# A change to a kernel

A Trainium2 kernel in raw Bass. Each change is traced through the code before it is run; then its result is given, and at the end why.

## The inputs

From the reference program:

~~~python
D_MODEL = 1024
BATCH = 1
SEQ = 256
DEPTH = 2
MIX_WIDTH = D_MODEL
ATTN_HEADS = 8
HEAD_DIM = 64
ATTN_WIDTH = ATTN_HEADS * HEAD_DIM
DILATED_PATTERNS = ((128, 1), (512, 4), (2048, 16))
QUERY_BLOCK = 128
ROPE_THETA = 500000.0
ROPE_DIM = HEAD_DIM // 4
POOL_WINDOWS = (2, 4, 8, 16)
POOL_GROUPS = len(POOL_WINDOWS)
POOL_WIDTH = MIX_WIDTH - ATTN_WIDTH
POOL_GROUP_DIM = POOL_WIDTH // POOL_GROUPS
AB_IN_WIDTH = 3 * ATTN_WIDTH + POOL_WIDTH
SGU_CHUNK = 128
SGU_GROUPS = 8
SGU_WIDTH = MIX_WIDTH
SGU_GROUP_DIM = SGU_WIDTH // SGU_GROUPS
PEER_HEADS = 8
PEER_N_KEYS = 128
PEER_EXPERTS = PEER_N_KEYS * PEER_N_KEYS
PEER_TOPK = 16
PEER_QUERY_DIM = 256
PEER_HALF_DIM = PEER_QUERY_DIM // 2
PEER_TOKEN_BLOCK = 512
N_EVEN = (DEPTH + 1) // 2
N_ODD = DEPTH // 2
RMS_EPS = 1e-6
NEG_INF = -1e30
kernel_name = "hybrid_dilated_pool_sgu_peer_encoder"
_drawn_inputs = setup_inputs
def setup_inputs(seed: int = 0) -> dict:
    key = jax.random.key(seed)
    ks = jax.random.split(key, 20)
    f32 = jnp.float32
    def nrm(k, shape, scale):
        return jax.random.normal(k, shape, f32) * scale
    return {
        "x": nrm(ks[0], (BATCH, SEQ, D_MODEL), 1.0),
        "norm_mix": 1.0 + nrm(ks[1], (DEPTH, D_MODEL), 0.02),
        "norm_ffn": 1.0 + nrm(ks[2], (DEPTH, D_MODEL), 0.02),
        "norm_final": 1.0 + nrm(ks[3], (D_MODEL,), 0.02),
        "ab_w_in": nrm(ks[4], (N_EVEN, D_MODEL, AB_IN_WIDTH), D_MODEL ** -0.5),
        "ab_w_out": nrm(ks[5], (N_EVEN, MIX_WIDTH, D_MODEL), MIX_WIDTH ** -0.5),
        "pool_w": nrm(ks[6], (N_EVEN, POOL_GROUPS, POOL_GROUP_DIM, POOL_GROUP_DIM), POOL_GROUP_DIM ** -0.5),
        "pool_scale": 1.0 + nrm(ks[7], (N_EVEN, POOL_WIDTH), 0.02),
        "c_w_in": nrm(ks[8], (N_ODD, D_MODEL, 2 * SGU_WIDTH), D_MODEL ** -0.5),
        "c_norm": 1.0 + nrm(ks[9], (N_ODD, SGU_WIDTH), 0.02),
        "c_w_s": nrm(ks[10], (N_ODD, SGU_GROUPS, SGU_CHUNK, SGU_CHUNK), SGU_CHUNK ** -0.5),
        "c_b_s": 1.0 + nrm(ks[11], (N_ODD, SGU_GROUPS, SGU_CHUNK), 0.02),
        "c_w_out": nrm(ks[12], (N_ODD, SGU_WIDTH, D_MODEL), SGU_WIDTH ** -0.5),
        "peer_w_q": nrm(ks[13], (DEPTH, D_MODEL, PEER_HEADS * PEER_QUERY_DIM), D_MODEL ** -0.5),
        "peer_sub_keys": nrm(ks[14], (DEPTH, PEER_HEADS, 2, PEER_N_KEYS, PEER_HALF_DIM), PEER_HALF_DIM ** -0.5),
        "peer_w_down": nrm(ks[15], (DEPTH, PEER_EXPERTS, D_MODEL), D_MODEL ** -0.5),
        "peer_w_up": nrm(ks[16], (DEPTH, PEER_EXPERTS, D_MODEL), PEER_HEADS ** -0.5),
    }
def setup_inputs(seed=0):
    import zlib
    import numpy as np
    out = dict(_drawn_inputs(seed))
    spreads = {}
    factors = {}
    for name, (base, spread) in spreads.items():
        noise = np.random.default_rng([zlib.crc32(name.encode()), seed]).standard_normal(out[name].shape)
        drawn = base * np.exp(spread * noise) if base else spread * noise
        out[name] = __import__('jax').numpy.asarray(drawn.astype(out[name].dtype))
    for name, factor in factors.items():
        out[name] = (out[name] * factor).astype(out[name].dtype)
    return out
~~~

## The kernel

This version passes the check below. Parts that the changes do not touch are left out, as marked.

~~~python
from contextlib import ExitStack
import numpy as np
import concourse.bass as bass
from concourse import mybir
F32 = mybir.dt.float32
F32R = mybir.dt.float32r
I32 = mybir.dt.int32
U32 = mybir.dt.uint32
ALU = mybir.AluOpType
ACT = mybir.ActivationFunctionType
AX = mybir.AxisListType
P = 128
LAYERS = 2
SEQ = 256
TILES = SEQ // P
DM = 1024
DC = DM // P
PROJ = 2048
NB = PROJ // 512
EPS = 1e-6
HALF = DM // 2
QUARTERS = 4
HEADS = 8
HD = 64
ROT = HD // 8
WINDOWS = (2, 4, 8, 16)
# ... lines 27 to 29 left out
HALVES = 2 * RH
KEYS = 128
# ... lines 32 to 35 left out
BLOCKS = KEYS
RAW = 4
WHI = 4
WLO = 2
TOK = 4
SPARSE = 64
MORE = 32
DENSE_FROM = SPARSE + MORE
DENSE = SEQ - DENSE_FROM
PARTS = P // MORE
PICKS = RH * TOPK // 2
# ... lines 47 to 53 left out
POOL_TOK = TOK // 2
IN_BLOCKS, OUT_BLOCKS, Q_BLOCKS = 16, 8, 16
MIX_BLOCKS = IN_BLOCKS + OUT_BLOCKS + Q_BLOCKS
Q_FROM = IN_BLOCKS + OUT_BLOCKS
UP_FROM = MIX_BLOCKS + BLOCKS
LAYER = UP_FROM + BLOCKS
# ... lines 60 to 65 left out
G_FROM = 80
DOWN_BANKS = (0, 1, 4)
SLOTS = len(DOWN_BANKS)
G_TO = G_FROM + TGROUPS
ONES_FROM, ROWS_AT, ONES = 12, 8, 432
# ... lines 71 to 87 left out
    filled, last, uses = [0] * RING, [None] * RING, []
# ... lines 89 to 93 left out
        last[slot] = n
    return uses
UP_RAW = 16
UP_CYCLES = (BLOCKS - UP_RAW) // UP_RAW
LAST_FROM, TURNED = BLOCKS - UP_RAW // 2, 4
# ... lines 99 to 104 stand in the diff
WS_AT = 2048
CN_AT = 3072
BS_AT = 4096
POOLM_AT = 4608
POOLED_AT = 6656
POOLW_AT = 7680
LN_AT = 8192
ROT_AT = 8704
QT_AT = 9216
PROJ_AT = 16384
# ... lines 115 to 118 left out
HN_AT = 30720
GF_AT = 13312
# ... lines 121 to 136 left out
def build_trunk(nc, x_d, gam_d, gfin_d, tab_d, ident_d, iota_d, lncount_d, poolm_d, poolw_d,
                pscale_d, wm_d, ws_d, bs_d, cnorm_d, subk_d, wd_d, wu_d, gff_d, sel_d, rows_d, out_d):
    ctx = ExitStack()
    with ctx:
        def sb(name, shape, dt):
            return ctx.enter_context(nc.sbuf_tensor(name, shape, dt))
        def sem(name):
            return ctx.enter_context(nc.semaphore(name))
        arena = sb("arena", [P, BLOCKS * SEQ], F32)
        xs = sb("xs", [P, TILES, DM], F32)
        ret = sb("ret", [P, DC * SEQ], F32)
        oh_buf = sb("oh_buf", [P, 2 * TOK * P], F32)
        with nc.sbuf_tensor("hT_hi", [P, DC * SEQ], F32R) as hT_hi:
# ... lines 150 to 152 left out
        with nc.sbuf_tensor("hT_lo", [P, DC * SEQ], F32R) as hT_lo:
# ... lines 154 to 156 left out
        with nc.sbuf_tensor("w_hi", [P, WHI * DM], F32R) as w_hi:
            pass
        w_raw = sb("w_raw", [P, WHI, DM], F32)
        with nc.sbuf_tensor("w_lo", [P, WLO, DM], F32R) as w_lo:
            pass
        low_rows = sb("low_rows", [P, WLO, DM], F32)
        ident = sb("ident", [P, P], F32)
        iota = sb("iota", [P, P], F32)
        gam = sb("gam", [P, 2 * LAYERS, DC], F32)
        pscale = sb("pscale", [P, len(WINDOWS)], F32)
# ... lines 167 to 175 left out
        sel = sb("sel", [P, 4 * P + PARTS], F32)
        ps = ctx.enter_context(nc.psum_tensor("ps", [P, 8, 512], F32))
# ... lines 178 to 185 left out
        H = at(0, BLOCKS, DENSE)
        rot = at(ROT_AT, 4, 2 * HEADS, ROT)
        proj = at(PROJ_AT, TILES, PROJ)
        u_sb = at(PROJ_AT, TILES, DM)
# ... lines 190 to 194 left out
        poolm = at(POOLM_AT, TILES, len(WINDOWS), SEQ)
        pooledT = at(POOLED_AT, len(WINDOWS), SEQ)
# ... lines 197 to 202 left out
        hn = at(HN_AT, TILES, DM)
        qT = at(QT_AT, HALVES, SEQ)
        subk = at(SUBK_AT, HALVES, KEYS)
# ... lines 206 to 212 left out
        lncount = at(LN_AT, TILES * SEQ)
        poolw = at(POOLW_AT, len(WINDOWS), P)
        gff = at(GF_AT, DM)
# ... lines 216 to 243 left out
        hh = hT_hi[:, :].rearrange("p (c t) -> p c t", t=SEQ)
        hl = hT_lo[:, :].rearrange("p (c t) -> p c t", t=SEQ)
        whs = w_hi[:, :].rearrange("p (s n) -> p s n", s=WHI)
# ... lines 247 to 259 left out
        consts_loaded, tabs_loaded = sem("consts_loaded"), sem("tabs_loaded")
        pool_tabs_loaded = sem("pool_tabs_loaded")
        subk_loaded = sem("subk_loaded")
        sgu_loaded, gfin_loaded = sem("sgu_loaded"), sem("gfin_loaded")
        raw_full = [sem(f"raw_full{s}") for s in range(RAW)]
        down_full = [sem(f"down_full{s}") for s in range(WHI)]
        up_full = {j: sem(f"up_full{j}") for j in range(UP_RAW) if j not in range(8, 8 + RAW)}
        out_stored = sem("out_stored")
        sumsq_done, total_done, std_done, rinv_done = (
# ... lines 269 to 275 stand in the diff
        pool_psum, pooled_sb, poolmix_psum = sem("pool_psum"), sem("pooled_sb"), sem("poolmix_psum")
        rot_done, qkT_psum, qkT_sb = sem("rot_done"), sem("qkT_psum"), sem("qkT_sb")
        s_psum, nmax_done, exp_done, p_done = sem("s_psum"), sem("nmax_done"), sem("exp_done"), sem("p_done")
        pT_psum, pT_sb, pv_psum = sem("pT_psum"), sem("pT_sb"), sem("pv_psum")
        vn_done, sgu_psum, gated_done = sem("vn_done"), sem("sgu_psum"), sem("gated_done")
        gT_psum = sem("gT_psum")
# ... lines 282 to 284 left out
        whi_done, wlo_pool, w_used = sem("whi_done"), sem("wlo_pool"), sem("w_used")
        h_done, h_psum, hmul_done = sem("h_done"), sem("h_psum"), sem("hmul_done")
        gff_loaded, hng_done, h_rows_psum = sem("gff_loaded"), sem("hng_done"), sem("h_rows_psum")
# ... lines 288 to 300 left out
        def blocks(eng, body, first, last, slots=RAW):
            with eng.Fori(first // slots, last // slots) as i:
                for j in range(slots):
                    body(i * slots + j, j)
# ... lines 305 to 323 left out
        def _(sp):
            for l in range(LAYERS):
                def load(src, row, used, count, s):
                    sp.wait_ge(used, count)
                    sp.dma_start(raw[:, s, :], src[l, bass.ds(row, 1)].rearrange("b p n -> p (b n)")
                                 ).then_inc(raw_full[s], 16)
                if l == 0:
                    for s in range(RAW):
                        if s in (0, 2):
# ... lines 333 to 341 stand in the diff
                    sp.dma_start(iota[:, :], iota_d).then_inc(tabs_loaded, 16)
# ... lines 343 to 367 stand in the diff
                        sp.dma_start(raw[:, j, :], row).then_inc(raw_full[j], 16)
                    else:
                        sp.dma_start(down_raw[j], row).then_inc(down_full[j - RAW], 16)
                for j in range(RAW):
                    sp.wait_ge(wlo_pool, (l + 1) * MIX_BLOCKS - RAW + 1 + j)
                    load_down(j, j)
                for j in range(RAW, DOWN_RAW):
                    sp.wait_ge(w_used, l * LAYER + MIX_BLOCKS - WHI + 1 + j - RAW)
                    load_down(j, j)
                sp.wait_ge(hng_done, l + 1)
                sp.wait_ge(w_used, l * LAYER + MIX_BLOCKS)
                for i in range(PARTS):
                    sp.dma_start(more_rows[i * MORE:(i + 1) * MORE, :],
                                 gff[SPARSE:DENSE_FROM, :]).then_inc(more_rows_sb, 16)
                def load_down_again(b, j):
                    sp.wait_ge(w_used, l * LAYER + MIX_BLOCKS + b - DOWN_RAW + 1)
# ... lines 384 to 401 left out
                def load_first(j):
                    sp.wait_ge(w_used, l * LAYER + UP_FROM - UP_RAW + j + 1)
# ... lines 404 to 413 left out
                def load_up_again(b, j):
                    if j % 2 == 0:
                        sp.wait_ge(w_used, l * LAYER + UP_FROM + b - UP_RAW + 1)
                        load_up(b, j)
                blocks(sp, load_up_again, UP_RAW, UP_RAW * UP_CYCLES, UP_RAW)
                for j in range(UP_RAW // 2):
                    load_up_again(UP_RAW * UP_CYCLES + j, j)
                if l + 1 < LAYERS:
                    for s in range(RAW):
                        sp.wait_ge(w_used, (l + 1) * LAYER - 3 * UP_RAW // 2 + s + 1)
                        sp.dma_start(raw[:, s, :], wm_d[l + 1, s]).then_inc(raw_full[s], 16)
                else:
                    sp.wait_ge(w_used, l * LAYER + UP_FROM + SMALL_FREE_AT)
                    sp.dma_start(cnorm, gfin_d).then_inc(gfin_loaded, 16)
# ... lines 428 to 435 stand in the diff
                else:
                    sp.wait_ge(hn_done, QUARTERS * LAYERS + k + 1)
                sp.dma_start(out_d[:, t, ks], hn[:, t, ks]).then_inc(out_stored, 16)
            sp.wait_ge(out_stored, 16 * QUARTERS)
        @block.gpsimd
        def _(pool):
            for l in range(LAYERS):
                def low_part(b, s, first=False):
                    n = b + l * LAYER
                    pool.wait_ge(whi_done, b + 1 + l * MIX_BLOCKS)
                    if b < WLO and l:
                        pool.wait_ge(w_used, n - UP_RAW // 2 + 1)
                    elif not first:
                        pool.wait_ge(w_used, n - WLO + 1)
                    nc.gpsimd.tensor_tensor(w_lo[:, s % WLO, :], raw[:, s, :],
                                            whs[:, s].bitcast(F32), ALU.subtract).then_inc(wlo_pool, 1)
# ... lines 452 to 495 left out
            for k in range(2):
                ks = slice(k * HALF, (k + 1) * HALF)
                pool.wait_ge(x_ready, 8 * LAYERS - 4 + TILES * (k + 1))
# ... lines 499 to 501 left out
        def _(act):
            norms, primes = [0], [0]
            def prime(func):
                if primes[0]:
                    act.wait_ge(prime_done, primes[0])
                nc.scalar.activation(primed[:, :], ident[:, 0:1], func).then_inc(prime_done, 1)
                primes[0] += 1
            def norm_stats(src, junk, ready, base, order=((0, 0), (0, 1), (1, 0), (1, 1))):
                norms[0] += 1
                for i, (t, k) in enumerate(order):
                    ks = slice(k * HALF, (k + 1) * HALF)
                    if ready is not None:
                        act.wait_ge(ready, base + i + 1)
                    nc.scalar.activation(junk[:, t, ks], src[:, t, ks], ACT.Square,
                                         accum_out=sumsq[:, k, t:t + 1]).then_inc(sumsq_done, 1)
                act.wait_ge(total_done, norms[0])
                nc.scalar.activation(std[:, :], total[:, :], ACT.Sqrt).then_inc(std_done, 1)
            def high_part(n, s, first=False, less=0, after_up=False):
                act.wait_ge(raw_full[s], (n - s) * (16 // RAW) + 16 - less)
                if after_up:
                    act.wait_ge(w_used, n - UP_RAW - WHI + 1)
                elif not first:
                    act.wait_ge(w_used, n - WHI + 1)
                nc.scalar.activation(whs[:, s], raw[:, s, :], ACT.Copy).then_inc(whi_done, 1)
            def up_loads_short(l):
# ... lines 527 to 544 stand in the diff
                def high(b):
                    high_part(b + l * LAYER, b % RAW, less=up_loads_short(l))
                for b in range(4, 8):
                    high(b)
                prime(ACT.Sqrt)
                norm_stats(xs, hn, None, 0)
# ... lines 551 to 561 stand in the diff
                            o = f * DM + k * 512
                            nc.scalar.activation(proj[:, t, o:o + 512], src, ACT.Copy,
                                                 scale=rinv[:, 0, t:t + 1]).then_inc(proj_sb, 1)
                        else:
                            dst = (u_sb if f else v_sb)[:, t, k * 512:(k + 1) * 512]
                            nc.scalar.activation(dst, src, ACT.Gelu_apprx_tanh,
                                                 scale=rinv[:, 0, t:t + 1]).then_inc(proj_sb, 1)
                for b in range(8, 12):
                    high(b)
                if l == 0:
# ... lines 572 to 577 left out
                    def take_probsT(h):
                        act.wait_ge(pT_psum, h + 1)
                        nc.scalar.activation(probsT[:, h, :], ps[:, h % 4, :], ACT.Copy).then_inc(pT_sb, 1)
# ... lines 581 to 586 left out
                    for h in range(1, 4):
                        exponents(h)
                    high(16)
                    take_projection(1)
# ... lines 591 to 604 stand in the diff
                    exponents(7)
                    take_probsT(2)
                    for b in range(18, 20):
                        high(b)
# ... lines 609 to 612 left out
                    take_probsT(HEADS - 1)
                    high(22)
                    high(23)
                    for j in range(HEADS // 2):
                        act.wait_ge(pv_psum, j + 1)
                        nc.scalar.activation(hh[:, j, :], ps[:, j, 0:SEQ], ACT.Copy).then_inc(hh_done, 1)
                else:
# ... lines 620 to 623 left out
                    norm_stats(v_sb, vn, proj_sb, 8 * l)
                    for b in range(13, 16):
                        high(b)
                    prime(ACT.Gelu_apprx_tanh)
                    for b in range(16, 19):
# ... lines 629 to 643 stand in the diff
                        if i % 4 < 3:
                            act.wait_ge(q_summed, 6 * l + 3 * f + i % 4 + 1)
                        else:
                            act.wait_ge(w_used, l * LAYER + Q_FROM + (f + 1) * DC)
                        nc.scalar.activation(qT[:, 2 * i:2 * i + 2, :],
                                             ps[:, i, :].rearrange("p (c t) -> p c t", t=SEQ),
                                             ACT.Copy).then_inc(qT_sb, 1)
                high(Q_FROM + 4)
                for b in range(Q_FROM + 5, Q_FROM + 12):
                    high(b)
                    if b < Q_FROM + 9:
                        act.wait_ge(hng_done, l + 1)
                        act.wait_ge(normed_psum, (DC // 2) * (l + 1))
                        for c in (2 * (b - Q_FROM - 5), 2 * (b - Q_FROM - 5) + 1):
                            o = c % 2 * SEQ + DENSE_FROM
                            nc.scalar.activation(hT[:, c, :], ps[:, 4 + c // 2, o:o + DENSE], ACT.Copy,
                                                 scale=gam[:, 2 * l + 1, c:c + 1]).then_inc(hT_done, 1)
# ... lines 661 to 664 left out
                for i in range(8):
                    act.wait_ge(sc_psum, 8 * l + i + 1)
                    nc.scalar.activation(scores[i // 4][:, i % 4 * 512:(i % 4 + 1) * 512], ps[:, i, :], ACT.Copy,
                                         scale=rinv[:, 2, i // 4:i // 4 + 1]).then_inc(sc_sb, 1)
                def take_hidden(b):
                    act.wait_ge(w_used, b + 1 + l * LAYER + MIX_BLOCKS)
                    nc.scalar.activation(block_of(b), down_psum(b % SLOTS), ACT.Gelu_apprx_tanh).then_inc(h_done, 1)
                def activate_hidden(b):
                    act.wait_ge(w_used, b + 1 + l * LAYER + MIX_BLOCKS)
                    part = down_psum(b % SLOTS)
                    nc.scalar.activation(part, part, ACT.Gelu_apprx_tanh).then_inc(h_psum, 1)
                def write_ones(i):
# ... lines 677 to 679 left out
                    first = G_FROM * DENSE + i * ONES
# ... lines 681 to 684 left out
                def take_picks(i):
                    act.wait_ge(pair_found, PIECES * l + i + 1)
                    for half in range(2):
                        here, size = slice(half * SPARSE, (half + 1) * SPARSE), PICKS // PIECES
                        first = half * PICKS + i * size
# ... lines 690 to 701 left out
                def finish_one_hots(g):
# ... lines 703 to 712 left out
                    for k in range(POOL_TOK, TOK):
                        t = token_of(g) + k
                        nc.scalar.activation(oh1g[:, g % 2, k, :], oh1g[:, g % 2, k, :], ACT.Copy,
                                             scale=gT[:, t:t + 1]).then_inc(oh1_act, 1)
# ... lines 717 to 761 left out
                def load_up_between(b, j):
                    if j % 2:
                        act.wait_ge(w_used, l * LAYER + UP_FROM + b - UP_RAW + 1)
# ... lines 765 to 769 left out
                act.wait_ge(w_used, l * LAYER + UP_FROM + UPT_FREE_AT)
                nc.scalar.activation(upT[:, :, 0:DENSE_FROM],
                                     ident[:, 0:1].unsqueeze(1).to_broadcast([P, DC, DENSE_FROM]), ACT.Copy,
                                     scale=0.0).then_inc(upT_zero, 1)
                if l + 1 < LAYERS:
                    for s in range(RAW):
                        high_part((l + 1) * LAYER + s, s, less=up_loads_short(l + 1), after_up=True)
                for g, chunks in enumerate(UP_BANKS):
                    act.wait_ge(up_summed, l * len(UP_BANKS) + g + 1)
                    nc.scalar.activation(upT[:, chunks[0]:chunks[-1] + 1, DENSE_FROM:], up_psum(g),
                                         ACT.Copy).then_inc(upT_done, 1)
            act.wait_ge(row_used, LAYERS * GATHERS)
            norm_stats(xs, vn, x_ready, 8 * LAYERS - 4, order=((1, 0), (0, 0), (1, 1), (0, 1)))
            act.wait_ge(rinv_done, norms[0])
            for k in range(2):
# ... lines 785 to 800 stand in the diff
                pe.wait_ge(whi_done, b + 1 + l * MIX_BLOCKS)
            def low_ready(b, l):
                pe.wait_ge(wlo_pool, b + 1 + l * MIX_BLOCKS)
            def products(part, c, w, t, banks, start=False, stop=False):
                for k in range(2):
                    last = mm(ps[:, banks + 2 * t + k, :], part[:, c, t * P:(t + 1) * P],
                              w[:, k * HALF:(k + 1) * HALF], start, stop)
                return last
            def tokens_times_block(operand_low, low, c, s, banks, first):
                for t in range(TILES):
                    products(hh, c, whs[:, s], t, banks, start=first)
                pe.wait_ge(*operand_low)
                for t in range(TILES):
                    products(hl, c, whs[:, s], t, banks)
                pe.wait_ge(*low)
# ... lines 816 to 834 stand in the diff
                    operand_low, low = (hl_done, 3 * DC * l + operand), (wlo_pool, b + 1 + l * MIX_BLOCKS)
# ... lines 836 to 842 stand in the diff
                        if l == 0:
                            pe.wait_ge(x_loaded[k], 16)
                        else:
                            pe.wait_ge(x_ready, 8 * l - TILES * (1 - k))
                        transpose_half(xs, far, hT_psum, k)
                    if l == 0:
                        if b == TURN_QK:
                            pe.wait_ge(rot_done, TILES)
                            transpose_tokens(proj, 0, qkT_psum)
                        elif b in SCORE_BEFORE:
# ... lines 853 to 862 left out
                    elif b == MIX_BEFORE:
                        pe.wait_ge(sgu_loaded, 48)
                        pe.wait_ge(proj_sb, 12)
# ... lines 866 to 877 left out
                if l == 0:
                    def transpose_probs(h):
                        pe.wait_ge(p_done, TILES * (h + 1))
                        if h < 4:
                            pe.wait_ge(nmax_done, h + 5)
                        else:
                            pe.wait_ge(pT_sb, h - 3)
                        for k in range(TILES):
                            for t in range(TILES):
                                o = k * SEQ + t * P
                                last = nc.tensor.transpose(ps[:, h % 4, o:o + P],
# ... lines 889 to 914 stand in the diff
                        for h in (2 * j, 2 * j + 1):
                            r = slice(h % 2 * HD, (h % 2 + 1) * HD)
                            for k in range(TILES):
                                v = proj[:, k, 2 * 512 + h * HD:2 * 512 + (h + 1) * HD]
                                last = mm(ps[r, j, 0:SEQ], v, probsT[:, h, k * SEQ:(k + 1) * SEQ],
                                          k == 0, k == TILES - 1)
                        last.then_inc(pv_psum, 1)
                    for j in range(HEADS // 2):
# ... lines 923 to 936 stand in the diff
                    pe.wait_ge(hh_done, operand)
# ... lines 938 to 944 stand in the diff
                    if b == DC:
                        pe.wait_ge(hT_done, DC * (l + 1))
                    s = b % RAW
                    def queries(m):
                        return ps[:, 4 * f + m // 2, m % 2 * SEQ:(m % 2 + 1) * SEQ], slice(m * P, (m + 1) * P)
                    def add(m, w, part, start=False, stop=False):
                        out, ms = queries(m)
                        return mm(out, w[:, ms], part[:, c, :], start and m % 2 == 0, stop, shared=True)
                    w = w_lo[:, s % WLO]
                    if c == DC - 1:
                        low_ready(Q_FROM + b, l)
                        for m in range(8):
# ... lines 957 to 959 left out
                            if m % 2:
                                last.then_inc(w_used if m == 7 else q_summed, 1)
# ... lines 962 to 1090 left out
        def _(dve):
# ... lines 1092 to 1098 left out
            def norm_scale(kind):
# ... lines 1100 to 1102 left out
                nc.vector.scalar_tensor_tensor(total[:, :], sumsq[:, 0, :], DM * EPS, sumsq[:, 1, :],
                                               ALU.add, ALU.add).then_inc(total_done, 1)
# ... lines 1105 to 1114 left out
            def norm_tokens():
                norm_scale(2)
                for i in range(QUARTERS):
                    k, t = divmod(i, TILES)
                    ks = slice(k * HALF, (k + 1) * HALF)
# ... lines 1120 to 1122 left out
            def split_chunks(chunks, bank_of, scale):
                for i, c in enumerate(chunks):
                    hh_need = hh_seen[0] + (i // 2 * 2 + 2)
                    dve.wait_ge(hh_done, hh_need)
                    bank, o = bank_of(c)
                    src = ps[:, bank, o:o + SEQ]
                    if scale is None:
                        ins = nc.vector.tensor_tensor(hl[:, c, :], src, hh[:, c, :].bitcast(F32), ALU.subtract)
                    else:
                        ins = nc.vector.scalar_tensor_tensor(hl[:, c, :], src, scale(c),
# ... lines 1133 to 1144 stand in the diff
                split_chunks(range(DC), paired(far), lambda c: gam[:, 2 * l, c:c + 1])
                norm_scale(0)
                if l == 0:
                    dve.wait_ge(tabs_loaded, 80)
                    for t in range(TILES):
                        dve.wait_ge(proj_sb, 2 * (t + 1))
                        qk = proj[:, t, 0:2 * 512].rearrange("p (h d) -> p h d", d=HD)
                        summed = ps[:, 2 * t:2 * t + 2, :].rearrange("p b (h d) -> p (b h) d", d=HD)
                        s1, s2 = summed[:, :, 0:ROT], summed[:, :, ROT:2 * ROT]
                        cos = tab[:, 0, t, :].unsqueeze(1).to_broadcast([P, 2 * HEADS, ROT])
# ... lines 1155 to 1167 left out
                        nc.vector.tensor_tensor(qk[:, :, ROT:2 * ROT], rot[:, 1], s1, ALU.add).then_inc(rot_done, 1)
# ... lines 1169 to 1180 left out
                    def normalise(h):
                        dve.wait_ge(exp_done, TILES * (h + 1))
                        step(nc.vector.reciprocal(rowinv[:, h, :], rowsum[:, h, :]))
                        settle()
                        for t in range(TILES):
                            p = probs[:, h, t * SEQ:(t + 1) * SEQ]
                            nc.vector.tensor_scalar(p, p, rowinv[:, h, t:t + 1], None,
                                                    ALU.mult).then_inc(p_done, 1)
                    for h in range(4):
                        weigh(h)
                    normalise(0)
# ... lines 1192 to 1205 stand in the diff
                    for j in range(HEADS // 2):
                        dve.wait_ge(hh_done, hh_seen[0] + j + 1)
                        nc.vector.tensor_tensor(hl[:, j, :], ps[:, j, 0:SEQ], hh[:, j, :].bitcast(F32),
                                                ALU.subtract).then_inc(hl_done, 1)
                    hh_seen[0] += HEADS // 2
                else:
# ... lines 1212 to 1216 left out
                    for i in range(QUARTERS):
                        t, k = divmod(i, 2)
                        dve.wait_ge(sgu_psum, i + 1)
                        bias = bs[:, 4 * k:4 * k + 4].unsqueeze(2).to_broadcast([P, 4, P])
# ... lines 1221 to 1239 stand in the diff
                        some = rows[r:r + 8]
                        for half in (slice(0, 8), slice(8, 16)):
                            settle()
                            for vals, top, pos in some:
                                step(nc.vector.max(top[:, half], vals))
                            settle()
                            for vals, top, pos in some:
                                step(nc.vector.max_index(pos[:, half], top[:, half], vals))
                            if half.start == 0:
# ... lines 1249 to 1350 left out
                def build_first(g):
                    if g > 1:
                        dve.wait_ge(g_mm, g - 1 + gates_before)
                    first, size = token_of(g) + POOL_TOK, TOK - POOL_TOK
# ... lines 1355 to 1358 left out
                def gate(g, hiddens):
# ... lines 1360 to 1362 left out
                    part, gates = H[:, :, g * TOK:(g + 1) * TOK], ps[:, 5 + g % 2, :].rearrange("p (t i) -> p i t", t=TOK)
                    nc.vector.tensor_tensor(part, part, gates, ALU.mult).then_inc(gmul_done, 1)
                def hidden(b, gates=TGROUPS):
                    dve.wait_ge(h_psum, b - G_FROM + 1 + hiddens_before)
                    dve.wait_ge(gmul_done, gates + gates_before)
                    part = block_of(b)
# ... lines 1369 to 1409 left out
                for i, (t, k) in enumerate(((1, 0), (0, 0), (1, 1), (0, 1))):
                    dve.wait_ge(tiles_psum, 3 * l + min(i + 1, 3))
                    part = xs[:, t, k * HALF:(k + 1) * HALF]
# ... lines 1413 to 1428 left out
    lncount = np.where(count > 0, np.log(np.maximum(count, 1)), -1e30).astype(f)
    lncount = lncount.reshape(TILES, P, SEQ).transpose(1, 0, 2).reshape(P, TILES * SEQ)
    poolm = np.zeros((SEQ, len(WINDOWS), SEQ), f)
# ... lines 1432 to 1436 left out
    poolm = poolm.reshape(TILES, P, len(WINDOWS), SEQ).transpose(1, 0, 2, 3)
# ... lines 1438 to 1440 left out
    part = t[:, :PARTS] == p // MORE
    sel = np.concatenate([more, own, own.T, more.T, part], axis=1).astype(f)
# ... lines 1443 to 1454 left out
    half = DM // 2
# ... lines 1456 to 1477 left out
    order = ["x", "gam", "gfin", "tab", "ident", "iota", "lncount", "poolm", "poolw", "pscale",
             "wm", "ws", "bs", "cnorm", "subk", "wd", "wu", "gff", "sel", "rows"]
# ... lines 1480 to 1490 left out
~~~

## The check

Each version is built for the chip and then run in the instruction-level simulator with its race detector on. The run must end, and the outputs must be finite and agree with the reference within bounds. A version can fail by a data race, a semaphore race, a deadlock, NaN or inf, wrong values, a read of memory that it has not written, or a refusal by the build. The simulator fills memory that was never written with NaN and refuses most reads of bytes that still belong to an earlier tile. The race detector takes semaphore waits and drains, with what follows from them, as order. Queue order serves between TensorE's matmuls and transposes, except in the row-tile case below; on another engine it does not order a compute instruction's write after an earlier compute instruction's read, whatever the distance. It also counts as data races, when nothing orders them, two engines on one PSUM bank and 32-partition quadrant, reads included; two matmuls from different row tiles of one tiling mode into one bank and quadrant; and two Pool instructions in which different Q7 cores both read or both write the same 16 partitions, the cores being counted from each operand's start partition. A wait on an engine's compute instruction covers its earlier compute instructions. Most reads of SBUF or PSUM bytes last written under another tensor's name are refused, padding included.

## Change 1, to the kernel above

~~~diff
--- before.py
+++ after.py
@@ -99,6 +99,13 @@
 FIRST_FILLS, RAW_FILLS = UP_CYCLES + 2, UP_CYCLES
 UP_BANKS = ((0, 1, 2), (3, 4), (5, 6), (7,))
 UP_EARLY, UP_EARLY_AT = 5, 2 * DOWN_RAW
+BY_TILE = ((0, 0), (0, 1), (1, 0), (1, 1))
+BY_HALF = ((0, 0), (1, 0), (0, 1), (1, 1))
+POOLED_FIRST = ((0, 1), (1, 1), (0, 0), (1, 0))
+LAST_ORDER = ((BY_TILE, POOLED_FIRST, BY_HALF), (BY_TILE, BY_HALF, BY_HALF))
+POOL_BANKS, POOL_BANK_FREE = (5, 7, 4, 6), (6, 6, 7, 8)
+NORMED_BEFORE = DC // 2 + 1
+IN_ORDER, HALF_BANKS = (0, 1, 2, 3), (0, 2, 1, 3)
 TURN_QK, SCORE_BEFORE = 11, (12, 14)
 MIX_BEFORE = 14
 SUBK_AT = 0
@@ -269,7 +276,7 @@
             sem("sumsq_done"), sem("total_done"), sem("std_done"), sem("rinv_done"))
         hn_done, hT_psum, normed_psum = sem("hn_done"), sem("hT_psum"), sem("normed_psum")
         hh_done, hl_done = sem("hh_done"), sem("hl_done")
-        tile_summed, x_ready = sem("tile_summed"), sem("x_ready")
+        quarter_summed, x_ready = sem("quarter_summed"), sem("x_ready")
         prime_done = sem("prime_done")
         scaled_pool, scaled_act = sem("scaled_pool"), sem("scaled_act")
         proj_sb = sem("proj_sb")
@@ -333,9 +340,6 @@
                             k = s // 2
                             ks = slice(k * HALF, (k + 1) * HALF)
                             sp.dma_start(xs[:, :, ks], x_d[:, :, ks]).then_inc(x_loaded[k], 16)
-                            if k == 0:
-                                sp.dma_start(ident[:, :], ident_d).then_inc(consts_loaded, 16)
-                                sp.dma_start(gam[:, :, :], gam_d).then_inc(consts_loaded, 16)
                         sp.dma_start(raw[:, s, :], wm_d[l, s]).then_inc(raw_full[s], 16)
                     sp.dma_start(tab, tab_d).then_inc(tabs_loaded, 16)
                     sp.dma_start(pscale[:, :], pscale_d).then_inc(tabs_loaded, 16)
@@ -343,25 +347,23 @@
                 def load_mix(b, s):
                     load(wm_d, b, wlo_pool, l * MIX_BLOCKS + b - RAW + 1, s)
                 blocks(sp, load_mix, RAW, 2 * RAW)
-                if l:
+                if l == 0:
+                    sp.dma_start(lncount, lncount_d).then_inc(tabs_loaded, 16)
+                    sp.dma_start(sel[:, :], sel_d).then_inc(tabs_loaded, 16)
+                blocks(sp, load_mix, 2 * RAW, 3 * RAW)
+                if l == 0:
+                    sp.dma_start(poolm, poolm_d).then_inc(pool_tabs_loaded, 16)
+                    sp.dma_start(poolw, poolw_d).then_inc(pool_tabs_loaded, 16)
+                else:
                     sp.wait_ge(w_used, l * LAYER)
                     sp.dma_start(ws, ws_d).then_inc(sgu_loaded, 16)
                     sp.dma_start(bs, bs_d).then_inc(sgu_loaded, 16)
                     sp.dma_start(cnorm, cnorm_d).then_inc(sgu_loaded, 16)
-                    sp.dma_start(gff, gff_d[l]).then_inc(gff_loaded, 16)
-                    sp.dma_start(subk, subk_d[l]).then_inc(subk_loaded, 16)
-                    blocks(sp, load_mix, 2 * RAW, MIX_BLOCKS)
-                else:
-                    sp.dma_start(lncount, lncount_d).then_inc(tabs_loaded, 16)
-                    sp.dma_start(sel[:, :], sel_d).then_inc(tabs_loaded, 16)
-                    blocks(sp, load_mix, 2 * RAW, 3 * RAW)
-                    sp.dma_start(poolm, poolm_d).then_inc(pool_tabs_loaded, 16)
-                    sp.dma_start(poolw, poolw_d).then_inc(pool_tabs_loaded, 16)
-                    blocks(sp, load_mix, 3 * RAW, 5 * RAW)
-                    sp.dma_start(gff, gff_d[l]).then_inc(gff_loaded, 16)
-                    blocks(sp, load_mix, 5 * RAW, 6 * RAW)
-                    sp.dma_start(subk, subk_d[l]).then_inc(subk_loaded, 16)
-                    blocks(sp, load_mix, 6 * RAW, MIX_BLOCKS)
+                blocks(sp, load_mix, 3 * RAW, 5 * RAW)
+                sp.dma_start(gff, gff_d[l]).then_inc(gff_loaded, 16)
+                blocks(sp, load_mix, 5 * RAW, 6 * RAW)
+                sp.dma_start(subk, subk_d[l]).then_inc(subk_loaded, 16)
+                blocks(sp, load_mix, 6 * RAW, MIX_BLOCKS)
                 def load_down(b, j):
                     row = wd_d[l, bass.ds(b, 1)].rearrange("b p n -> p (b n)")
                     if j < RAW:
@@ -428,8 +430,7 @@
                 for j in range(UP_RAW // 2):
                     sp.wait_ge(w_used, (l + 1) * LAYER - UP_RAW + j + 1)
                     load_up(LAST_FROM + j, j)
-            for i in range(QUARTERS):
-                k, t = divmod(i, TILES)
+            for t, k in ((0, 0), (1, 0), (1, 1)):
                 ks = slice(k * HALF, (k + 1) * HALF)
                 if t == 0:
                     sp.wait_ge(scaled_act, k + 1)
@@ -527,18 +528,23 @@
                 return l * (LAYER // RAW - fills) * 16
             def high_parts(first, last):
                 blocks(act, lambda n, s: high_part(n, s, less=up_loads_short(first // LAYER)), first, last)
-            def split_chunks(ready, base, bank, scale, chunks=range(DC)):
+            def split_chunks(ready, base, bank, scale, chunks=range(DC), banks=IN_ORDER):
                 for c in chunks:
                     act.wait_ge(ready, base + c // 2 + 1)
-                    src = ps[:, bank + c // 2, c % 2 * SEQ:(c % 2 + 1) * SEQ]
+                    src = ps[:, bank + banks[c // 2], c % 2 * SEQ:(c % 2 + 1) * SEQ]
                     nc.scalar.activation(hh[:, c, :], src, ACT.Copy, scale=scale(c)).then_inc(hh_done, 1)
-            high_part(0, 0, first=True)
+            nc.scalar.dma_start(ident[:, :], ident_d).then_inc(consts_loaded, 16)
+            nc.scalar.dma_start(gam[:, :, :], gam_d).then_inc(consts_loaded, 16)
             act.wait_ge(consts_loaded, 32)
             for l in range(LAYERS):
                 near, far = 4 * l, 4 - 4 * l
                 for k in range(2):
-                    split_chunks(hT_psum, 8 * l, far, lambda c: gam[:, 2 * l, c:c + 1],
-                                 range(k * DC // 2, (k + 1) * DC // 2))
+                    for half in range(2):
+                        first = k * DC // 2 + half * DC // 4
+                        split_chunks(hT_psum, 8 * l, far, lambda c: gam[:, 2 * l, c:c + 1],
+                                     range(first, first + DC // 4))
+                        if l == 0 and first == 0:
+                            high_part(0, 0, first=True)
                     if l == 0:
                         for s in range(1 + 2 * k, 3 + k):
                             high_part(s, s, first=True)
@@ -551,11 +557,10 @@
                 in_norm = norms[0]
                 def take_projection(f):
                     act.wait_ge(rinv_done, in_norm)
-                    for i in range(QUARTERS):
-                        t, k = divmod(i, 2)
-                        if i == 0:
-                            act.wait_ge(tile_summed, 3 * l + f + 1)
-                        elif i == 2:
+                    for i, (t, k) in enumerate(LAST_ORDER[l][f]):
+                        if i < QUARTERS - 1:
+                            act.wait_ge(quarter_summed, (3 * l + f) * (QUARTERS - 1) + i + 1)
+                        else:
                             act.wait_ge(w_used, l * LAYER + (f + 1) * DC)
                         src = ps[:, (far if f else near) + 2 * t + k, :]
                         if l == 0:
@@ -591,14 +596,14 @@
                     exponents(4)
                     for g in range(len(WINDOWS)):
                         act.wait_ge(pool_psum, g + 1)
-                        nc.scalar.activation(pooledT[:, g, :], ps[:, 4 + g, 0:SEQ],
+                        nc.scalar.activation(pooledT[:, g, :], ps[:, POOL_BANKS[g], 0:SEQ],
                                              ACT.Copy).then_inc(pooled_sb, 1)
+                    for g in range(len(WINDOWS)):
+                        act.wait_ge(poolmix_psum, g + 1)
+                        nc.scalar.activation(hh[:, 4 + g, :], ps[:, POOL_BANKS[g], SEQ:2 * SEQ], ACT.Copy,
+                                             scale=pscale[:, g:g + 1]).then_inc(hh_done, 1)
                     exponents(5)
                     take_probsT(0)
-                    for g in range(len(WINDOWS)):
-                        act.wait_ge(poolmix_psum, g + 1)
-                        nc.scalar.activation(hh[:, 4 + g, :], ps[:, 4 + g, SEQ:2 * SEQ], ACT.Copy,
-                                             scale=pscale[:, g:g + 1]).then_inc(hh_done, 1)
                     take_probsT(1)
                     exponents(6)
                     high(17)
@@ -629,15 +634,15 @@
                         high(b)
                     take_projection(1)
                     high(19)
-                    split_chunks(gT_psum, 0, near, lambda c: 1.0)
+                    split_chunks(gT_psum, 0, near, lambda c: 1.0, banks=HALF_BANKS)
                     for b in range(20, Q_FROM):
                         high(b)
                 prime(ACT.Sqrt)
                 for b in range(Q_FROM, Q_FROM + 3):
                     high(b)
-                split_chunks(hT_psum, 8 * l + 4, 4, lambda c: gam[:, 2 * l + 1, c:c + 1])
+                split_chunks(hT_psum, 8 * l + 4, 4, lambda c: gam[:, 2 * l + 1, c:c + 1], banks=HALF_BANKS)
                 high(Q_FROM + 3)
-                norm_stats(xs, hn, x_ready, 8 * l)
+                norm_stats(xs, hn, x_ready, 8 * l, order=BY_HALF)
                 query_norm = norms[0]
                 def take_queries(f):
                     for i in range(4 * f, 4 * f + 4):
@@ -785,16 +790,18 @@
                 part = hn[:, 0, k * HALF:(k + 1) * HALF]
                 act.wait_ge(scaled_pool, k + 1)
                 nc.scalar.activation(part, part, ACT.Copy, scale=rinv[:, 0, 0:1]).then_inc(scaled_act, 1)
+            act.wait_ge(scaled_act, 2)
+            nc.scalar.dma_start(out_d[:, 0, HALF:], hn[:, 0, HALF:]).then_inc(out_stored, 16)
         @block.tensor
         def _(pe):
             def mm(out, lhsT, rhs, start=True, stop=True, shared=False):
                 return nc.tensor.matmul(out, lhsT, rhs, start=start, stop=stop, skip_group_check=shared)
-            def transpose_tokens(src, bank, done, pairs=range(DC // 2)):
+            def transpose_tokens(src, bank, done, pairs=range(DC // 2), banks=IN_ORDER):
                 for i in pairs:
                     for c in (2 * i, 2 * i + 1):
                         for t in range(TILES):
                             o = (c % 2) * SEQ + t * P
-                            last = nc.tensor.transpose(ps[:, bank + i, o:o + P],
+                            last = nc.tensor.transpose(ps[:, bank + banks[i], o:o + P],
                                                        src[:, t, c * P:(c + 1) * P], ident[:, :])
                     last.then_inc(done, 1)
             def high_ready(b, l):
@@ -816,19 +823,22 @@
                 for t in range(TILES):
                     last = products(hh, c, w_lo[:, s % WLO], t, banks)
                 last.then_inc(w_used, 1)
-            def last_tokens_times_block(operand_low, low, c, s, banks):
-                for t in range(TILES):
-                    products(hh, c, whs[:, s], t, banks)
+            def last_tokens_times_block(operand_low, low, c, s, banks, order):
+                def quarter(part, w, t, k, stop=False):
+                    return mm(ps[:, banks + 2 * t + k, :], part[:, c, t * P:(t + 1) * P],
+                              w[:, k * HALF:(k + 1) * HALF], False, stop)
+                for t, k in order:
+                    quarter(hh, whs[:, s], t, k)
                     pe.wait_ge(*operand_low)
-                    products(hl, c, whs[:, s], t, banks)
+                    quarter(hl, whs[:, s], t, k)
                     pe.wait_ge(*low)
-                    products(hh, c, w_lo[:, s % WLO], t, banks, stop=True).then_inc(
-                        w_used if t else tile_summed, 1)
+                    quarter(hh, w_lo[:, s % WLO], t, k, stop=True).then_inc(
+                        w_used if (t, k) == order[-1] else quarter_summed, 1)
             pe.wait_ge(consts_loaded, 32)
             for l in range(LAYERS):
                 near, far = 4 * l, 4 - 4 * l
-                def transpose_half(src, bank, done, k):
-                    transpose_tokens(src, bank, done, range(k * DC // 4, (k + 1) * DC // 4))
+                def transpose_half(src, bank, done, k, banks=IN_ORDER):
+                    transpose_tokens(src, bank, done, range(k * DC // 4, (k + 1) * DC // 4), banks)
                 def multiply(b, i, c, operand, banks):
                     pe.wait_ge(hh_done, 3 * DC * l + operand)
                     high_ready(b, l)
@@ -836,7 +846,7 @@
                     if i < DC - 1:
                         tokens_times_block(operand_low, low, c, b % RAW, banks, i == 0)
                     else:
-                        last_tokens_times_block(operand_low, low, c, b % RAW, banks)
+                        last_tokens_times_block(operand_low, low, c, b % RAW, banks, LAST_ORDER[l][b // DC])
                 for b in range(IN_BLOCKS):
                     if b == 0 or b == 2:
                         k = b // 2
@@ -889,26 +899,26 @@
                                                            probs[:, h, t * SEQ + k * P:t * SEQ + (k + 1) * P],
                                                            ident[:, :])
                         last.then_inc(pT_psum, 1)
-                    pe.wait_ge(proj_sb, 2 * NB)
+                    transpose_probs(0)
+                    transpose_probs(1)
                     pe.wait_ge(pool_tabs_loaded, 32)
                     for g in range(len(WINDOWS)):
+                        pe.wait_ge(proj_sb, POOL_BANK_FREE[g])
                         o = 3 * 512 + g * P
                         for t in range(TILES):
-                            last = mm(ps[:, 4 + g, 0:SEQ], proj[:, t, o:o + P], poolm[:, t, g, :],
+                            last = mm(ps[:, POOL_BANKS[g], 0:SEQ], proj[:, t, o:o + P], poolm[:, t, g, :],
                                       t == 0, t == TILES - 1)
                         last.then_inc(pool_psum, 1)
-                    transpose_probs(0)
-                    transpose_probs(1)
                     for g in range(len(WINDOWS)):
                         pe.wait_ge(pooled_sb, g + 1)
-                        mm(ps[:, 4 + g, SEQ:2 * SEQ], poolw[:, g, :], pooledT[:, g, :]
+                        mm(ps[:, POOL_BANKS[g], SEQ:2 * SEQ], poolw[:, g, :], pooledT[:, g, :]
                            ).then_inc(poolmix_psum, 1)
+                    transpose_probs(2)
                     for i in range(len(WINDOWS)):
-                        transpose_probs(2 + i)
+                        transpose_probs(3 + i)
                         if i == 0:
                             pe.wait_ge(hl_done, DC + len(WINDOWS))
                         multiply(IN_BLOCKS + i, i, 4 + i, DC + len(WINDOWS), far)
-                    transpose_probs(HEADS - 2)
                     transpose_probs(HEADS - 1)
                     for j in range(HEADS // 2):
                         pe.wait_ge(pT_sb, j + 5)
@@ -923,14 +933,14 @@
                         multiply(IN_BLOCKS + 4 + j, 4 + j, j, DC + len(WINDOWS) + j + 1, far)
                 else:
                     for k in range(2):
-                        pe.wait_ge(gated_done, 3 + k)
-                        transpose_half(u_sb, near, gT_psum, k)
+                        pe.wait_ge(gated_done, TILES * (k + 1))
+                        transpose_half(u_sb, near, gT_psum, k, HALF_BANKS)
                     pe.wait_ge(proj_sb, 8 * LAYERS)
                     for c in range(DC):
                         multiply(IN_BLOCKS + c, c, c, DC + c + 1, far)
                 for k in range(2):
-                    pe.wait_ge(x_ready, 8 * l + 3 + k)
-                    transpose_half(xs, 4, hT_psum, k)
+                    pe.wait_ge(x_ready, 8 * l + TILES * (k + 1))
+                    transpose_half(xs, 4, hT_psum, k, HALF_BANKS)
                 for b in range(Q_BLOCKS):
                     f, c = divmod(b, DC)
                     operand = DC * (3 * l + 2) + (DC if f else c + 1)
@@ -938,7 +948,7 @@
                     if b:
                         pe.wait_ge(hl_done, operand)
                     high_ready(Q_FROM + b, l)
-                    if b == DC // 2:
+                    if b == NORMED_BEFORE:
                         pe.wait_ge(hn_done, QUARTERS * (l + 1))
                         pe.wait_ge(hl_done, 3 * DC * (l + 1))
                         transpose_tokens(hn, 4, normed_psum)
@@ -1133,12 +1143,11 @@
                                                              hh[:, c, :].bitcast(F32), ALU.mult, ALU.subtract)
                     ins.then_inc(hl_done, 1)
                 hh_seen[0] += len(chunks)
-            def paired(bank):
-                return lambda c: (bank + c // 2, c % 2 * SEQ)
-            def add_tile(t, bank):
-                for k in range(2):
-                    part = xs[:, t, k * HALF:(k + 1) * HALF]
-                    nc.vector.tensor_tensor(part, part, ps[:, bank + k, :], ALU.add).then_inc(x_ready, 1)
+            def paired(bank, banks=IN_ORDER):
+                return lambda c: (bank + banks[c // 2], c % 2 * SEQ)
+            def add_quarter(t, k, bank):
+                part = xs[:, t, k * HALF:(k + 1) * HALF]
+                nc.vector.tensor_tensor(part, part, ps[:, bank + 2 * t + k, :], ALU.add).then_inc(x_ready, 1)
             dve.wait_ge(consts_loaded, 32)
             for l in range(LAYERS):
                 near, far = 4 * l, 4 - 4 * l
@@ -1192,14 +1201,15 @@
                     normalise(1)
                     for h in range(4, HEADS):
                         weigh(h)
-                        normalise(h - 2)
+                        if h < HEADS - 1:
+                            normalise(h - 2)
                     def normalise_last():
-                        normalise(HEADS - 2)
-                        normalise(HEADS - 1)
+                        for h in range(HEADS - 3, HEADS):
+                            normalise(h)
                     for g in range(len(WINDOWS)):
                         dve.wait_ge(hh_done, hh_seen[0] + g + 1)
                         nc.vector.scalar_tensor_tensor(
-                            hl[:, 4 + g, :], ps[:, 4 + g, SEQ:2 * SEQ], pscale[:, g:g + 1],
+                            hl[:, 4 + g, :], ps[:, POOL_BANKS[g], SEQ:2 * SEQ], pscale[:, g:g + 1],
                             hh[:, 4 + g, :].bitcast(F32), ALU.mult, ALU.subtract).then_inc(hl_done, 1)
                     hh_seen[0] += len(WINDOWS)
                     normalise_last()
@@ -1221,19 +1231,20 @@
                         biased = ps[:, near + i, :].rearrange("p (g c) -> p g c", c=P)
                         step(nc.vector.tensor_tensor(biased, biased, bias, ALU.add))
                     settle()
-                    for i in range(QUARTERS):
-                        t, k = divmod(i, 2)
+                    for i, (t, k) in enumerate(LAST_ORDER[l][1]):
                         ks = slice(k * HALF, (k + 1) * HALF)
                         dve.wait_ge(proj_sb, 12 + i + 1)
-                        nc.vector.tensor_tensor(u_sb[:, t, ks], u_sb[:, t, ks], ps[:, near + i, :],
+                        nc.vector.tensor_tensor(u_sb[:, t, ks], u_sb[:, t, ks], ps[:, near + 2 * t + k, :],
                                                 ALU.mult).then_inc(gated_done, 1)
-                    split_chunks(range(DC), paired(near), None)
-                dve.wait_ge(tile_summed, 3 * (l + 1))
-                add_tile(0, far)
-                dve.wait_ge(w_used, l * LAYER + Q_FROM)
-                add_tile(1, far + 2)
+                    split_chunks(range(DC), paired(near, HALF_BANKS), None)
+                for i, (t, k) in enumerate(LAST_ORDER[l][2]):
+                    if i < QUARTERS - 1:
+                        dve.wait_ge(quarter_summed, (3 * l + 2) * (QUARTERS - 1) + i + 1)
+                    else:
+                        dve.wait_ge(w_used, l * LAYER + Q_FROM)
+                    add_quarter(t, k, far)
                 dve.wait_ge(x_ready, 8 * l + 4)
-                split_chunks(range(DC), paired(4), lambda c: gam[:, 2 * l + 1, c:c + 1])
+                split_chunks(range(DC), paired(4, HALF_BANKS), lambda c: gam[:, 2 * l + 1, c:c + 1])
                 norm_tokens()
                 def top16(rows, t):
                     for r in range(0, len(rows), 8):
~~~

### Trace

1. Hunks in order.
- Constants: orders, POOL_BANKS, HALF_BANKS, NORMED_BEFORE = 5.
- `tile_summed` becomes `quarter_summed`.
- SP: `ident` and `gam` loads leave; layer 1's mix loads 8..11 move before the SGU loads, and gff and subk move later; the out store for (t,k)=(0,1) leaves.
- ACT: issues `ident`, `gam`; `high_part(0)` moves; `split_chunks` takes a bank map; `take_projection` goes by quarter; pool evacuation uses banks 5,7,4,6 and precedes `exponents(5)`; the query norm goes by half; ACT stores one output quarter.
- PE: last block by quarter; probs transposes reordered around the pool matmuls; gated and x transposes by half into mapped banks; normed transposes at b == 5.
- DVE: `add_quarter`, gating order, `normalise(5)` deferred.

2. Constants loads. `consts_loaded` gets 16+16 from ACT's queue, and ACT, PE and DVE wait for 32, the full total, so landing order does not matter. ACT issues both before its own wait. A DMA from the scalar queue is HWDGE by the Trainium skill's DMA page, and both are plain copies.

3. Start-up deadlock? PE at b = 0 transposes half 0 (`hT_psum` to 2), then needs `hh_done` 1 and `whi_done` 1. ACT takes chunks 0,1 after `hT_psum` 1, then `high_part(0)`, then chunks 2,3 (first = 0*4+1*2 = 2), then highs 1,2. PE signals both pairs before any multiply. With k = 1, chunks 4..7 follow the b = 2 transposes, which need blocks 0 and 1, whose highs are already issued. No cycle; `whi_done` still counts blocks 0,1,2,3 in order.

4. SP, layer 1. Load 11 waits `wlo_pool` 40+8; the wait `w_used >= l * LAYER` still precedes ws, bs and cnorm. PE needs `sgu_loaded` 48 only before block 14, and loads 12..15 come after. Does the later gff or subk arrive in a region used meanwhile? The old order held both live from that earlier point to their consumers, so nothing else could use those bytes then. Does late arrival deadlock? Load 19 needs low part 15 and load 23 low part 19, neither of which depends on gff or subk as far as the printed lines show. The mix loads before and after still cover 4..39 once each. Layer 0's order is unchanged: `tabs_loaded` still totals 80.

5. Quarter counts. Three groups per layer give 3 increments each: layer 1, f=1 starts at (3+1)*3 = 12, and the out group at 15. PE increments on the `stop` matmul of a quarter, and the last quarter increments `w_used`. `LAST_ORDER[l][b // DC]`: b = 7 gives 0, 15 gives 1, 23 gives 2. ACT and DVE iterate the same tuples with thresholds i+1, the fourth on `w_used`: (f+1)*8, or Q_FROM = 24. The quarters occupy distinct banks `banks + 2t + k`, so ACT reading one bank while PE writes the next does not collide. All matmuls there have start False, so no bank is cleared. Repeated `pe.wait_ge` calls are harmless.

6. Layer 0 pool banks: is a bank written while ACT or a projection still needs it? f=1 order is (0,1),(1,1),(0,0),(1,0): with far = 4, banks 5,7,4,6, making `proj_sb` 5,6,7,8. Group 0 (bank 5) reads `proj` columns 1536.. of both tiles, exactly quarters (0,1) and (1,1), waiting for 6; bank 7 also 6; bank 4 waits 7; bank 6 waits 8. Each bank is free by then. The poolmix matmul into columns 256..511 starts after `pooled_sb` g+1, so ACT has left bank g. DVE's hl read of the same bank waits for the matching `hh_done`. `multiply(16)` into banks 4..7 waits `hl_done` DC+4, after all four DVE reads. The v slices of `proj` need 8, met through group 3's wait.

7. Circular wait among probs, pool and normalise? PE does t(0), t(1) needing `p_done` 2, 4 and `nmax_done` 5, 6. DVE reaches weigh(5) after normalise(2), which needs exponents 0..2; ACT issues these before `take_projection(1)`. So t(0), t(1) do not need pool results. Then pool; ACT's exponents(4) needs weigh(4) only. DVE after weigh(6) runs normalise(4), then weigh(7), then hl for the pool chunks, which need ACT's four poolmix copies; those now precede exponents(5). ACT's exponents 5,6,7 need maxima already made before the hl pass. normalise 5,6,7 follow. normalise(3), between weigh(5) and weigh(6), needs exponents(3), long done.

8. Last probs trips. t(2) needs `p_done` 6, `nmax_done` 7; t(3) needs 8 and 8, then multiply(16). t(4): `pT_sb` 1, then 17; t(5): `pT_sb` 2 and normalise(5), then 18; t(6): `pT_sb` 3, then 19; t(7): `pT_sb` 4. ACT's take(2) comes before highs 18 and 19 and needs only t(2). High 20 needs `w_used` 17, that is block 16, which precedes t(4). The ACT lines holding takes 3..6 are left out; relative to before, each of t(3)..t(6) comes earlier against the multiplies, and the `pT_sb` each needs up to t(6) is supplied by printed earlier takes. Banks h % 4 keep their `pT_sb` and `nmax_done` guards.

9. Layer 1 gating. `proj_sb` base is 8+4 = 12; DVE gates (0,0),(1,0),(0,1),(1,1) against banks near+0,2,1,3, and the mixing bank index i equals 2t+k. PE's half 0 waits `gated_done` 2, transposes chunks 0..3 of both tiles into near+0 and near+2, just read; half 1 waits 4 and takes near+1, near+3. ACT and DVE use `HALF_BANKS[c // 2]` alike, pairs signalled in order. v uses BY_TILE, matching the default order of `norm_stats(v_sb...)`.

10. Out projection and x. Adds go by half: `x_ready` 8l+2 frees columns 0..511 of both tiles, and in layer 0 banks 4 and 6, exactly where HALF_BANKS sends half 0; 5 and 7 follow at 8l+4. In layer 1 far = 0, while banks 4..7 hold gT data whose hl reads the multiplies already required. Could queries overwrite banks 0..3 before the last add there? PE issues them after its wait on 8+4. ACT's BY_HALF order matches `x_ready` increments and indexes `sumsq[:, k, t]` accordingly.

11. Normed transposes at b = 5. PE's `high_ready(Q_FROM + 5)` comes first, and ACT issues that high before waiting `normed_psum`; its stats and highs +3, +4 lie earlier. Banks 4..7 are unused until b = 8 and `hl_done` 24(l+1) is awaited. Some Pool order of hng is left out; nothing printed makes it depend on b = 4.

12. Stores. ACT waits `scaled_act` 2 on its own engine before the DMA reads hn[0, HALF:]. SP covers (0,0),(1,0),(1,1) with its old waits: `hn_done` for t = 1, `scaled_act` 1 for (0,0). `out_stored` has four 16s and SP waits for 64, so mixed queues cannot satisfy it early.

13. Forecast. The riskiest new access is the pool matmul into bank 5 while projection quarters are still being taken; `pe.wait_ge(proj_sb, POOL_BANK_FREE[g])` together with the matching quarter order closes it. No printed line yields a race, a wrong index or a cycle; the remaining doubt lies in left-out ACT and Pool lines. A pass is expected.

Verdict before the run: it passes the check (chance of passing: 88 in 100).

### Result

The version passed the check. It also gave the right result on a Trainium2 chip.

## Why change 1 passed

A near version failed with a data race:

~~~text
PsumBankConflict: PSUM bank conflict (core 0): PE WRITE(ps) and the earlier DVE READ(ps) both use PSUM bank 5, partitions 0-31, and nothing orders them: the earlier instruction is DVE instruction #80 and engine PE is only synchronized with DVE instructions through #79.
Prior Instruction I-12361 : DVE TensorTensor wait:S[quarter_summed]>=9 out=[dt.float32@xs_set+512:[[2048, 128], [1, 512]]] in=[dt.float32@xs_set+512:[[2048, 128], [1, 512]], dt.float32@ps_set+2560:[[4096, 128], [1, 512]]] op=AluOpType.add  update:S[x_ready]++1
[cut]
~~~

From that version to this one (the hunks that bear on the fault; 3 others are left out):

~~~diff
--- before.py
+++ after.py
@@ -106,4 +106,5 @@
 POOL_BANKS, POOL_BANK_FREE = (5, 7, 4, 6), (6, 6, 7, 8)
 NORMED_BEFORE = DC // 2 + 1
+IN_ORDER, HALF_BANKS = (0, 1, 2, 3), (0, 2, 1, 3)
 TURN_QK, SCORE_BEFORE = 11, (12, 14)
 MIX_BEFORE = 14
@@ -528,8 +529,8 @@
             def high_parts(first, last):
                 blocks(act, lambda n, s: high_part(n, s, less=up_loads_short(first // LAYER)), first, last)
-            def split_chunks(ready, base, bank, scale, chunks=range(DC)):
+            def split_chunks(ready, base, bank, scale, chunks=range(DC), banks=IN_ORDER):
                 for c in chunks:
                     act.wait_ge(ready, base + c // 2 + 1)
-                    src = ps[:, bank + c // 2, c % 2 * SEQ:(c % 2 + 1) * SEQ]
+                    src = ps[:, bank + banks[c // 2], c % 2 * SEQ:(c % 2 + 1) * SEQ]
                     nc.scalar.activation(hh[:, c, :], src, ACT.Copy, scale=scale(c)).then_inc(hh_done, 1)
             nc.scalar.dma_start(ident[:, :], ident_d).then_inc(consts_loaded, 16)
@@ -640,5 +641,5 @@
                 for b in range(Q_FROM, Q_FROM + 3):
                     high(b)
-                split_chunks(hT_psum, 8 * l + 4, 4, lambda c: gam[:, 2 * l + 1, c:c + 1])
+                split_chunks(hT_psum, 8 * l + 4, 4, lambda c: gam[:, 2 * l + 1, c:c + 1], banks=HALF_BANKS)
                 high(Q_FROM + 3)
                 norm_stats(xs, hn, x_ready, 8 * l, order=BY_HALF)
@@ -796,10 +797,10 @@
             def mm(out, lhsT, rhs, start=True, stop=True, shared=False):
                 return nc.tensor.matmul(out, lhsT, rhs, start=start, stop=stop, skip_group_check=shared)
-            def transpose_tokens(src, bank, done, pairs=range(DC // 2)):
+            def transpose_tokens(src, bank, done, pairs=range(DC // 2), banks=IN_ORDER):
                 for i in pairs:
                     for c in (2 * i, 2 * i + 1):
                         for t in range(TILES):
                             o = (c % 2) * SEQ + t * P
-                            last = nc.tensor.transpose(ps[:, bank + i, o:o + P],
+                            last = nc.tensor.transpose(ps[:, bank + banks[i], o:o + P],
                                                        src[:, t, c * P:(c + 1) * P], ident[:, :])
                     last.then_inc(done, 1)
@@ -837,6 +838,6 @@
             for l in range(LAYERS):
                 near, far = 4 * l, 4 - 4 * l
-                def transpose_half(src, bank, done, k):
-                    transpose_tokens(src, bank, done, range(k * DC // 4, (k + 1) * DC // 4))
+                def transpose_half(src, bank, done, k, banks=IN_ORDER):
+                    transpose_tokens(src, bank, done, range(k * DC // 4, (k + 1) * DC // 4), banks)
                 def multiply(b, i, c, operand, banks):
                     pe.wait_ge(hh_done, 3 * DC * l + operand)
@@ -940,5 +941,5 @@
                 for k in range(2):
                     pe.wait_ge(x_ready, 8 * l + TILES * (k + 1))
-                    transpose_half(xs, 4, hT_psum, k)
+                    transpose_half(xs, 4, hT_psum, k, HALF_BANKS)
                 for b in range(Q_BLOCKS):
                     f, c = divmod(b, DC)
@@ -1143,6 +1144,6 @@
                     ins.then_inc(hl_done, 1)
                 hh_seen[0] += len(chunks)
-            def paired(bank):
-                return lambda c: (bank + c // 2, c % 2 * SEQ)
+            def paired(bank, banks=IN_ORDER):
+                return lambda c: (bank + banks[c // 2], c % 2 * SEQ)
             def add_quarter(t, k, bank):
                 part = xs[:, t, k * HALF:(k + 1) * HALF]
@@ -1244,5 +1245,5 @@
                     add_quarter(t, k, far)
                 dve.wait_ge(x_ready, 8 * l + 4)
-                split_chunks(range(DC), paired(4), lambda c: gam[:, 2 * l + 1, c:c + 1])
+                split_chunks(range(DC), paired(4, HALF_BANKS), lambda c: gam[:, 2 * l + 1, c:c + 1])
                 norm_tokens()
                 def top16(rows, t):
~~~

The likeliest break was the output projection's hand-over in layer 0. There `far` = 4, so `add_quarter` reads bank 4 + 2t + k and `BY_HALF` frees banks 4, 6, 5, 7 in that order. PE starts half 0 of the `xs` transposes after `x_ready` = `8 * l + TILES * (k + 1)` = 2, when only banks 4 and 6 have been added.

`HALF_BANKS` = (0, 2, 1, 3) sends half 0 into exactly banks 4 and 6, and half 1, after `x_ready` = 4, into 5 and 7. ACT's `split_chunks` and DVE's `paired` use the same map, so writes and reads agree.

The near version wrote `ps[:, bank + i, ...]`, so half 0 wrote banks 4 and 5. Its message shows the read left open: `quarter_summed` >= 9 is (0 + 2) * 3 + 3, the third add, (0,1). It reads `ps_set+2560`, which is bank 5, and updates `xs_set+512`. PE was synchronised only through #79, likely the second add, since it waited for 2.

The rule comes from the message and the check: two engines on one bank and quadrant need an order, even DVE reading. The Trainium skill's PSUM page says such a pair raises a collision on the chip. The gating path in layer 1 has the same shape and the same map; the printed message does not show whether it too fails without the map.

The trace in hindsight. Step 10 decided it: it matched `x_ready` 8l+2 to banks 4 and 6 in layer 0, "exactly where HALF_BANKS sends half 0", and 8l+4 to banks 5 and 7. Step 9 closed the same pattern for gating.

Step 13 picked the pool matmul into bank 5 as the riskiest access; the near run shows that the half transposes were at least as exposed.

Step 8 rested partly on left-out ACT lines for takes 3 to 6, step 11 on left-out Pool lines, and step 4 partly on a guess about late gff and subk. The pass settles these doubts for the simulator; the right result on the chip was reported separately.

To carry over. When the order in which PSUM banks are drained changes and a consumer's wait is lowered to match, list the banks freed at each semaphore value and check that the next writer's bank map names only those, with every reader using the same map.
